# A change to a kernel

A Trainium2 kernel in raw Bass. Each change is traced through the code before it is run; then its result is given, and at the end why.

## The inputs

From the reference program:

~~~python
D_MODEL = 1024
BATCH = 1
SEQ = 512
DEPTH = 2
GRID_W = 64
CTX_LEN = 256
HEAD_DIM = 64
GROUP_W = D_MODEL // 4
A_HEADS = GROUP_W // HEAD_DIM
A_KV = A_HEADS // 2
B_HEADS = GROUP_W // HEAD_DIM
B_KV = B_HEADS // 2
F_CH = 64
F_GROUPS = GROUP_W // F_CH
R_HEADS = GROUP_W // HEAD_DIM
MIX_W = 4 * GROUP_W
Q_BLOCK = 128
WINDOW = 128
RET_CHUNK = 128
ROPE_THETA = 10000.0
FF_DIM = -(-8 * D_MODEL // (3 * 256)) * 256
ALPHA = (2.0 * DEPTH) ** 0.25
BETA = (8.0 * DEPTH) ** -0.25
NORM_EPS = 1e-6
NEG_INF = -1e30
F32 = jnp.float32
SPLITS = (A_HEADS * HEAD_DIM, A_KV * HEAD_DIM, A_KV * HEAD_DIM,
          B_HEADS * HEAD_DIM, B_KV * HEAD_DIM, B_KV * HEAD_DIM,
          F_GROUPS * F_CH,
          GROUP_W, GROUP_W, GROUP_W, GROUP_W)
SPLIT_IDX = tuple(int(i) for i in np.cumsum(SPLITS)[:-1])
IN_W = sum(SPLITS)
kernel_name = 'hybrid_parallel_group_dit_block'
_drawn_inputs = setup_inputs
def setup_inputs(seed: int = 0) -> dict:
    key = jax.random.key(seed)
    ks = jax.random.split(key, 20)
    D = D_MODEL
    def nrm(k, shape, s):
        return jax.random.normal(k, shape, F32) * s
    gamma0 = 1.0 - 2.0 ** (-5.0 - jnp.arange(R_HEADS, dtype=F32))
    decay_logit = jnp.log(gamma0 / (1.0 - gamma0))
    return {
        'x': nrm(ks[0], (BATCH, SEQ, D), 1.0),
        'c': nrm(ks[1], (BATCH, D), 1.0),
        'ctx': nrm(ks[2], (BATCH, CTX_LEN, D), 1.0),
        'c_ctx': nrm(ks[3], (D,), 1.0),
        'w_mod': nrm(ks[4], (DEPTH, D, 6 * D), 0.5 * D ** -0.5),
        'b_mod': nrm(ks[5], (DEPTH, 6 * D), 0.02),
        'w_in': nrm(ks[6], (DEPTH, D, IN_W), D ** -0.5),
        'a_q_norm': 1.0 + nrm(ks[7], (DEPTH, HEAD_DIM), 0.02),
        'a_k_norm': 1.0 + nrm(ks[8], (DEPTH, HEAD_DIM), 0.02),
        'b_sink': nrm(ks[9], (DEPTH, B_HEADS), 0.5),
        'f_mix': nrm(ks[10], (DEPTH, F_GROUPS, F_CH, F_CH), F_CH ** -0.5),
        'r_decay': decay_logit[None, None, :] + nrm(ks[11], (DEPTH, 2, R_HEADS), 0.05),
        'r_gn_w': 1.0 + nrm(ks[12], (DEPTH, GROUP_W), 0.02),
        'w_out': nrm(ks[13], (DEPTH, MIX_W, D), BETA * MIX_W ** -0.5),
        'ln1_w': 1.0 + nrm(ks[14], (DEPTH, D), 0.02),
        'ln1_b': nrm(ks[15], (DEPTH, D), 0.02),
        'w_gate_up': nrm(ks[16], (DEPTH, D, 2 * FF_DIM), D ** -0.5),
        'w_down': nrm(ks[17], (DEPTH, FF_DIM, D), BETA * FF_DIM ** -0.5),
        'ln2_w': 1.0 + nrm(ks[18], (DEPTH, D), 0.02),
        'ln2_b': nrm(ks[19], (DEPTH, D), 0.02),
    }
def setup_inputs(seed=0):
    import zlib
    import numpy as np
    out = dict(_drawn_inputs(seed))
    spreads = {}
    factors = {'ctx': 3.921,
     'c_ctx': 2.954,
     'b_mod': 5.306,
     'a_q_norm': 33.922,
     'a_k_norm': 29.09,
     'b_sink': 25.64,
     'r_gn_w': 51.831}
    for name, (base, spread) in spreads.items():
        noise = np.random.default_rng([zlib.crc32(name.encode()), seed]).standard_normal(out[name].shape)
        drawn = base * np.exp(spread * noise) if base else spread * noise
        out[name] = __import__('jax').numpy.asarray(drawn.astype(out[name].dtype))
    for name, factor in factors.items():
        out[name] = (out[name] * factor).astype(out[name].dtype)
    return out
~~~

## The kernel

This version passes the check below. Parts that the changes do not touch are left out, as marked.

~~~python
from contextlib import ExitStack
import numpy as np
import concourse.bass as bass
from concourse import mybir
ALU = mybir.AluOpType
ACT = mybir.ActivationFunctionType
F32 = mybir.dt.float32
R32 = mybir.dt.float32r
AX = mybir.AxisListType.X
P = 128
D = 1024
DEPTH = 2
CTX, SEQ = 256, 512
TOK = CTX + SEQ
NT = TOK // P
CT = CTX // P
HD = 64
# ... lines 18 to 51 left out
def tables():
    f = np.float32
    t = {"ident": np.eye(P, dtype=f)}
# ... lines 55 to 58 left out
    pos = np.arange(SEQ)
# ... lines 60 to 64 left out
    for name, a in (("rope_grid", grid), ("rope_seq", seq)):
        t[name] = a.reshape(SEQ // P, P, 2, HD).transpose(1, 0, 2, 3).astype(f)
    q, j = np.arange(P)[:, None], np.arange(P)[None, :]
    t["mask"] = np.stack([np.where(j >= q, 0, NEG), np.where(j <= q, 0, NEG)], 1).astype(f)
    t["delta"] = (np.arange(-384, 768)[None, :] - q).astype(f)
    a = 2 * np.pi * (np.outer(np.arange(HD), np.arange(HD)) % HD) / HD
    ch = np.zeros((P, 2, P))
    for g in range(2):
        s = slice(g * HD, g * HD + HD)
        ch[s, 0, s] = np.cos(a) / np.sqrt(HD)
        ch[s, 1, s] = -np.sin(a) / np.sqrt(HD)
    t["chan"] = ch.astype(f)
    for name, n in (("dft_lat", SEQ), ("dft_ctx", CTX)):
# ... lines 78 to 82 left out
def build(nc, x, c, ctx_in, c_ctx, w_mod, b_mod, w_in, a_q_norm, a_k_norm, b_sink, f_mix, r_decay,
          r_gn_w, w_out, ln1_w, ln1_b, w_gate_up, w_down, ln2_w, ln2_b, out):
    tab = {k: nc.inline_tensor(v, name="tab_" + k)[tuple(slice(None) for _ in v.shape)] for k, v in tables().items()}
    stack = ExitStack()
    with stack:
        base = (nc.sbuf_base + 63) // 64 * 64
        at = [base]
        def place(name, shape, dt=F32, offset=None):
            size = int(np.prod(shape[1:])) * 4
            if offset is None:
                offset = at[0]
                at[0] += (size + 31) // 32 * 32
            return nc.alloc_sbuf_tensor_at(name, shape, dt, offset=offset)
        X = place("resid", [P, NT, D])
# ... lines 97 to 106 left out
        PR = at[0]
# ... lines 108 to 110 left out
        qk_attn = {"A": place("qk_A", [P, 3, TOK], offset=PR), "B": place("qk_B", [P, 3, TOK], offset=PR + 12288)}
        v_attn = {"A": place("v_A", [P, NT, P], offset=PR + 9216), "B": place("v_B", [P, NT, P], offset=PR + 21504)}
        q_ret = place("q_ret", [P, 2, TOK], offset=PR + 24576)
        k_ret = place("k_ret", [P, 2, TOK], offset=PR + 30720)
        v_ret = place("v_ret", [P, NT, 256], offset=PR + 36864)
        gate_ret = place("gate_ret", [P, NT, 256], offset=PR + 43008)
        u_four = place("u_four", [P, 2, TOK], offset=PR + 49152)
        post = place("post", [P, 2, 512], offset=PR + 55296)
        rope_grid = place("rope_grid", [P, 4, 2, HD], offset=PR + 60160)
        pre = place("pre", [P, NT, 512], offset=BR)
        tmp1 = place("tmp1", [P, 512], offset=BR + 12288)
# ... lines 122 to 128 stand in the diff
        strip_ctx = place("strip_ctx", [P, 2, 640], offset=BR + 7168)
        decayed = place("decayed", [P, 2, 512], offset=BR + 12288)
        dft_lat = place("dft_lat", [P, 4, 2, 512], offset=PR)
        o_ret = place("o_ret", [P, NT, 256], offset=PR + 16384)
        g_mat = place("g_mat", [P, 2, 256], offset=PR + 22528)
# ... lines 134 to 140 stand in the diff
        silu_g = place("silu_g", [P, 2, TOK], offset=PR + 33792)
        hs_hi = place("hs_hi", [P, 3, TOK], R32, offset=PR + 39936)
        hs_lo = place("hs_lo", [P, 3, TOK], R32, offset=PR + 49152)
        xn = place("xn", [P, 2, D], offset=PR + 39936)
        hbuf = place("hbuf", [P, 2, D], offset=PR + 48128)
        bc = place("bc", [P, 4, D], offset=BR)
        mod_acc_ffn = place("mod_acc_ffn", [P, 2, 2, 512], offset=PR + 39936)
        mod_tmp_ffn = place("mod_tmp_ffn", [P, 512], offset=PR + 48128)
        ident = place("ident", [P, P])
        rope_seq = place("rope_seq", [P, 4, 2, HD])
# ... lines 151 to 153 left out
        qk_w = place("qk_w", [P, 2, HD])
        st = place("st", [P, NT, 34])
        c_row = place("c_row", [2 * KC, P], offset=PR)
        c_silu = place("c_silu", [P, 2, KC])
        mod_col = place("mod_col", [P, 4, KC, 2])
        ssq = place("ssq", [P, NT, 6])
        rms = place("rms", [P, NT, 6])
        sink = place("sink", [P, 4])
        nsink = place("nsink", [P, 4])
        lg_raw = place("lg_raw", [P, 8])
        lg = place("lg", [P, 3, 4])
        rowmax = place("rowmax", [P, 4])
        negmax = place("negmax", [P, 4])
        expsum = place("expsum", [P, 4])
# ... lines 168 to 177 stand in the diff
        ps = stack.enter_context(nc.psum_tensor("ps", [P, 8, 512], F32))
        sems = {}
        def sem(*name):
            key = "_".join(str(n) for n in name)
            if key not in sems:
                sems[key] = stack.enter_context(nc.semaphore(key))
            return sems[key]
# ... lines 185 to 195 left out
        def block_tiles(l, b):
            return tiles_of(l) if b in (2, 4) else ALL
        def pre_count(l, b, n):
            return sum(len(block_tiles(l, a)) for a in range(b)) + n + 1
# ... lines 200 to 217 left out
        for key in ORDER:
            for i, _ in enumerate(MOD_BLOCKS.get(key[1], ())):
# ... lines 220 to 225 left out
        def acc_wait(e, l, seg, p, n, nt, last_slot):
            if n == nt - 1:
                e.wait_ge(ring_used, last_slot + 1)
            else:
                need(e, seg + "_acc", l, p * (nt - 1) + n + 1)
# ... lines 231 to 247 left out
        def attn_items(l):
            items = []
            for g in "AB":
                for t in tiles_of(l):
# ... lines 252 to 255 left out
                    else:
                        keys = [0, 1] + [k for k in (t - 1, t, t + 1) if CT <= k < NT]
# ... lines 258 to 272 left out
        FILL_NO = {item: n for n, item in enumerate(i for l in range(DEPTH)
# ... lines 274 to 276 left out
        POOL_NO = {item: n for n, item in enumerate(i for i in FILL_NO if not on_vector(i))}
# ... lines 278 to 283 left out
        def signals(name, l):
            if isinstance(l, tuple):
                if name == "scale_plus_1":
                    return 1
                if name == "h_half":
                    return 0 if l == (DEPTH - 1, 2) else NT if l[0] == "pre" else 2
                if l[0] == "pre":
                    return 0 if name in ("var1", "sd1") else NT
                return len(tiles_of(l[0]))
            nt, blocks = len(tiles_of(l)), [len(block_tiles(l, b)) for b in range(5)]
            n_attn, n_ret, need_ctx = len(attn_items(l)), len(ret_items(l)), l < DEPTH - 1
            return {
                "win_acc": sum(blocks) - 5, "wout_acc": 2 * (nt - 1), "dn_acc": 4 * (nt - 1),
                "pre_ready": sum(blocks), "post_ready": sum(blocks[:4]), "qk_T": sum(blocks[:4]),
                "qk_read": sum(blocks[:4]), "ssq_ready": NT, "rms_sd": NT, "qkw_in": 32 if l == 0 else 64,
# ... lines 299 to 309 stand in the diff
            }[name]
        def need(e, name, l, n):
            before = NORMS[:NORMS.index(l)] if isinstance(l, tuple) else range(l)
            e.wait_ge(sem(name), n + sum(signals(name, k) for k in before))
        block = stack.enter_context(nc.Block())
        @block.sync
        def _(sp):
# ... lines 317 to 325 left out
            for l, seg in ORDER:
                u0 = UNIT0[(l, seg)]
                if seg in MOD_BLOCKS:
                    for i, b in enumerate(MOD_BLOCKS[seg]):
                        m = BLOCK0[(l, seg)] + i
                        if m >= 2:
                            sp.wait_ge(mod_out, sum(MOD_OUT[MOD_KEYS[m - 2]]))
# ... lines 333 to 363 left out
            for n, t in enumerate(LAT):
# ... lines 365 to 368 left out
        def _(pool):
            def split(g, par, j, n_hi):
                nc.gpsimd.tensor_scalar(ring_hi[:, g % RING, :], stage[:, par, j * 512:(j + 1) * 512], 1.0, 0.0,
                                        ALU.mult, ALU.add).then_inc(w_hi, 1)
                pool.wait_ge(w_hi, n_hi)
                nc.gpsimd.tensor_tensor(ring_lo[:, g % RING, :], stage[:, par, j * 512:(j + 1) * 512],
                                        ring_hi[:, g % RING, :].bitcast(F32), ALU.subtract).then_inc(w_ready, 1)
            def mod_terms(item, k):
# ... lines 377 to 384 left out
                nc.gpsimd.tensor_scalar(tmp if k else acc, stage[:, u % 2, (k % 4) * 512:(k % 4 + 1) * 512],
                                        c_silu[:, 1, k:k + 1], 0.0, ALU.mult, ALU.add).then_inc(mod_product, 1)
# ... lines 387 to 390 left out
            def pads(l):
                items, rets = attn_items(l), ret_items(l)
                need(pool, "qk_read", l, sum(len(block_tiles(l, b)) for b in range(4)))
                for a in range(2):
                    other = slice((1 - a) * HD, (1 - a) * HD + HD)
                    z = nc.gpsimd.memset(padded[other, 2 * a:2 * a + 2, :], 0.0)
                need(pool, "pre_ready", l, pre_count(l, 4, len(block_tiles(l, 4)) - 1))
                for a in range(2):
                    z = nc.gpsimd.memset(q_pad_ret[slice((1 - a) * HD, (1 - a) * HD + HD), a, :], 0.0)
                z.then_inc(sem("pad_zero"), 1)
# ... lines 401 to 403 left out
                for i, (g, t, h, _) in enumerate(items):
# ... lines 405 to 407 left out
                    nc.gpsimd.tensor_scalar(padded[rows, h, :], qk_attn[g][rows, h % 2, t * P:(t + 1) * P], 1.0, 0.0,
                                            ALU.mult, ALU.add).then_inc(sem("q_pad"), 1)
# ... lines 410 to 414 left out
                def ret_pad(h):
# ... lines 416 to 419 left out
                    nc.gpsimd.tensor_scalar(q_pad_ret[rows, h % 2, cols], q_ret[rows, h // 2, cols], 1.0, 0.0,
                                            ALU.mult, ALU.add).then_inc(sem("ret_q_pad"), 1)
# ... lines 422 to 430 left out
            def norm_low(key, n, t):
                c = slice(t * P, (t + 1) * P)
                need(pool, "h_hi", key, n + 1)
                nc.gpsimd.tensor_tensor(act_lo[:, :, c], hbuf[:, n % 2, :].rearrange("p (k t) -> p k t", k=KC),
                                        act_hi[:, :, c].bitcast(F32), ALU.subtract).then_inc(sem("act_ready"), 1)
# ... lines 436 to 467 left out
        def _(pe):
# ... lines 469 to 530 left out
            def transposes(key, n):
                need(pe, "xn_ready", key, n + 1)
                if n > 0:
                    need(pe, "h_ready", key, n)
                    if shared_modulation(key, n - 1):
                        nt = NT if key[0] == "pre" else len(tiles_of(key[0]))
# ... lines 537 to 541 left out
            def project(l):
# ... lines 543 to 545 left out
                def tpose(b, n, t):
# ... lines 547 to 553 left out
                    mm.then_inc(sem("qk_T"), 1)
# ... lines 555 to 666 left out
            def retention(l):
# ... lines 668 to 671 left out
                def scores(i):
                    h, s, lat = items[i]
                    cols = slice(CTX, TOK) if lat else slice(0, CTX)
                    need(pe, "ret_q_pad", l, h + 1)
# ... lines 676 to 682 left out
                def values(i):
# ... lines 684 to 689 left out
                    for a in queries:
                        col = (a if lat else 4 + a) * HD
                        mm = nc.tensor.matmul(ps[:, 2 + h % 2, col:col + HD], decayed[:, i % 2, a * P:(a + 1) * P],
                                              v_ret[:, s, h * HD:(h + 1) * HD], start=(first and a == 0),
# ... lines 694 to 706 left out
            def fourier(l):
# ... lines 708 to 719 left out
                for n, t in enumerate(tiles):
                    if n >= 2:
                        need(pe, "ab_ready", l, n - 1)
# ... lines 723 to 725 left out
                    mm.then_inc(sem("ab_done"), 1)
                need(pe, "ab_ready", l, len(tiles))
# ... lines 728 to 744 left out
                                                      start=(n == 0), stop=(n == 3))
                                n += 1
                        mm.then_inc(sem("four_done"), 1)
                for n, t in enumerate(tiles):
                    need(pe, "y_ret_ready", l, n + 1)
# ... lines 750 to 756 stand in the diff
                nt = len(tiles)
                key = (l, 1)
                g = SLOT0[(l, "wout")]
                need(pe, "y_lo", l, nt)
                need(pe, "four_lo", l, 4 if l < DEPTH - 1 else 2)
                pe.wait_ge(mod_out_read, mod_done(l, "modG"))
                for j in range(8):
                    pe.wait_ge(w_ready, g + 1)
                    for n, t in enumerate(tiles):
                        s = slice(t * P, (t + 1) * P)
                        mm = product(ps[:, t, :], act_hi[:, j, s], act_lo[:, j, s], ring_hi[:, g % RING, :],
                                     ring_lo[:, g % RING, :], j == 0, j == 7)
                        if n == nt - 1:
# ... lines 770 to 774 left out
            def last_pass(l, key, tiles, seg, p, g, m, left, ready):
                nt = len(tiles)
                for n, t in enumerate(tiles):
                    s = slice(t * P, (t + 1) * P)
                    if m == 8:
                        need(pe, seg + "_read", l, (p - 1) * nt + n + 1)
                    for j in range(8):
# ... lines 782 to 788 left out
                        if n == nt - 1:
# ... lines 790 to 794 left out
                if key != (DEPTH - 1, 2):
                    for n in range(max(nt - 4, 0), nt):
                        transposes(key, n)
            def gate_up(l, fh):
# ... lines 799 to 802 left out
                def chunk(g, f, i, slot_base, hid_base, first_pair):
# ... lines 804 to 806 left out
                    for j in range(4):
                        pe.wait_ge(w_ready, slot_base + j)
                        for q in range(2):
                            k = 2 * j + q
                            for gu in range(2):
                                w = slice(q * 256 + gu * P, q * 256 + (gu + 1) * P)
                                wh, wl = ring_hi[:, (g + j) % RING, w], ring_lo[:, (g + j) % RING, w]
                                for r in range(parts):
                                    o = ps[:, bank + 2 * gu + r, 0:width]
                                    s = slice(lo_col + r * width, lo_col + (r + 1) * width)
# ... lines 817 to 829 left out
            def down(l, fh):
                tiles = tiles_of(l)
                nt = len(tiles)
                for dh in range(2):
                    p = 2 * fh + dh
                    n_outer = 3 if p == 3 else HALF
                    for j in range(n_outer):
# ... lines 837 to 840 left out
                        for n, t in enumerate(tiles):
# ... lines 842 to 859 left out
            nc.tensor.transpose(ps[:, 0, 0:2 * KC], c_row[:, :], ident[0:2 * KC, 0:2 * KC]).then_inc(sem("c_T"), 1)
# ... lines 861 to 886 left out
        def _(act):
            a = nc.scalar
            def mod_segment(l, seg):
                for i, b in enumerate(MOD_BLOCKS[seg]):
                    m = BLOCK0[(l, seg)] + i
                    n, k = MOD_OUT[(l, seg, i)]
                    if m >= 2:
                        act.wait_ge(mod_out, sum(MOD_OUT[MOD_KEYS[m - 2]]))
# ... lines 895 to 905 left out
            def mod_rows(item, bank):
                l, seg, i = item
                m = BLOCK0[(l, seg)] + i
                act.wait_ge(mod_out, sum(MOD_OUT[MOD_KEYS[m - 2]]))
# ... lines 910 to 925 left out
            def norm_steps(key, tiles):
                last = key == (DEPTH - 1, 2)
                nt = len(tiles)
# ... lines 929 to 931 left out
                for step in range(nt + 5):
                    for s in (5, 4, 3, 2, 1):
# ... lines 934 to 938 left out
                        if s == 1 and key[0] != "pre":
                            need(act, "var1", key, n + 1)
                            a.activation(st[:, t, 14:15], st[:, t, 13:14], ACT.Sqrt, bias=eps[:, :]).then_inc(sem("sd1"), 1)
                        elif s == 2 and not last:
                            need(act, "var2", key, n + 1)
                            a.activation(st[:, t, 31:32], st[:, t, 30:31], ACT.Sqrt, bias=eps[:, :]).then_inc(sem("sd2"), 1)
                        elif s == 3 and not last:
# ... lines 946 to 948 left out
                            a.activation(xn[:, n % 2, :], X[:, t, :], ACT.Identity, bias=st[:, t, 33:34],
                                         scale=st[:, t, 32:33]).then_inc(sem("xn_ready"), 1)
                        elif s == 4 and not last:
# ... lines 952 to 954 left out
                            for k in range(4 if shared_modulation(key, n) else 0, KC):
                                ins = a.activation(hbuf[:, n % 2, k * P:(k + 1) * P], ps[:, 6 + k // 4, (k % 4) * P:(k % 4 + 1) * P],
                                                   ACT.Identity, bias=mod_col[:, 2 * which, k, stream:stream + 1],
                                                   scale=mod_col[:, 2 * which + 1, k, stream:stream + 1])
# ... lines 959 to 965 left out
            def project(l):
                tp = [0]
                def read_T(b, n, t):
                    need(act, "qk_T", l, tp[0] + 1)
                    src = ps[:, 6 + tp[0] % 2, :].rearrange("p (k t) -> p k t", t=P)
                    s = slice(t * P, (t + 1) * P)
# ... lines 972 to 980 left out
                for b in range(5):
                    if 0 < b < 4:
                        if b == 1:
                            for n, t in enumerate(ALL):
                                need(act, "ssq_ready", l, n + 1)
                                a.activation(rms[:, t, :], ssq[:, t, :], ACT.Sqrt, bias=eps[:, :], scale=1.0 / HD).then_inc(sem("rms_sd"), 1)
                        for n, t in enumerate(block_tiles(l, b - 1)):
                            read_T(b - 1, n, t)
                    tiles = block_tiles(l, b)
                    for n, t in enumerate(tiles):
                        if n == len(tiles) - 1:
                            act.wait_ge(ring_used, win_last_slot(l, b) + 1)
                        else:
                            need(act, "win_acc", l, sum(len(block_tiles(l, q)) - 1 for q in range(b)) + n + 1)
                        if 0 < b < 4:
                            need(act, "post_ready", l, pre_count(l, b - 1, len(block_tiles(l, b - 1)) - 1))
# ... lines 997 to 1005 left out
                        else:
                            ins = a.activation(gate_ret[:, t, :], acc[:, 0:256], ACT.Silu)
                        ins.then_inc(sem("pre_ready"), 1)
                for n, t in enumerate(block_tiles(l, 3)):
                    read_T(3, n, t)
            def attention(l):
                items = attn_items(l)
                total = len(items)
                def probabilities(i):
# ... lines 1015 to 1020 left out
                    if g == "B":
                        a.activation(expsink[:, i % 4:i % 4 + 1], negmax[:, i % 4:i % 4 + 1], ACT.Exp, bias=sink[:, h:h + 1])
                    a.activation(probs[:, i % 3, 0:n], flat[:, 0:n], ACT.Exp, bias=negmax[:, i % 4:i % 4 + 1], scale=0.125,
# ... lines 1024 to 1045 left out
                    if s >= 4 and (s - 4) % 4 == 3 and s - 4 < total:
                        out_hi((s - 4) // 4)
                    i, q = divmod(s, 8)
                    if q in (2, 4) and 0 < i <= len(fill):
                        (mod_rows if q == 2 else mod_columns)(fill[i - 1], 7)
            def retention(l):
# ... lines 1052 to 1071 stand in the diff
                    if need_ctx:
                        a.activation(o_ret[:, 0:CT, h * HD:(h + 1) * HD], src[:, 4:6, :], ACT.Copy, scale=0.125)
                    a.activation(o_ret[:, CT:NT, h * HD:(h + 1) * HD], src[:, 0:4, :], ACT.Copy, scale=0.125).then_inc(sem("o_ret_ready"), 1)
                strips(0)
                strips(1)
                fill = ret_fill(l)
# ... lines 1078 to 1084 left out
                            mod_columns(fill[h], 6)
            def fourier(l):
                need_ctx = l < DEPTH - 1
                tiles = tiles_of(l)
                need(act, "ret_scores", l, len(ret_items(l)))
                act.dma_start(gn_w[:, :], r_gn_w[l].partition_broadcast(P)).then_inc(sem("gn_in"), 16)
# ... lines 1091 to 1104 stand in the diff
                if need_ctx:
                    for ch in range(2):
                        need(act, "four_done", l, 2 + ch + 1)
                        a.activation(act_hi[:, 4 + ch, 0:CTX], ps[:, ch, 0:CTX], ACT.Copy).then_inc(sem("four_hi"), 1)
                for n, t in enumerate(tiles):
# ... lines 1110 to 1117 stand in the diff
            def gate_half(l, fh):
                width, parts = (384, 2) if l < DEPTH - 1 else (512, 1)
                lo_col = 0 if l < DEPTH - 1 else CTX
                g0 = SLOT0[(l, f"gu{fh}")]
                def chunk(e, done, free):
                    act.wait_ge(ring_used, done)
# ... lines 1124 to 1134 left out
            def down_hi(l, fh):
                cols = slice(0 if l < DEPTH - 1 else CTX, TOK)
# ... lines 1137 to 1143 left out
            act.dma_start(sel[:, :], tab["sel"]).then_inc(const_in, 16)
            act.dma_start(ident[:, :], tab["ident"]).then_inc(const_in, 16)
            act.dma_start(rope_seq[:, :, :, :], tab["rope_seq"]).then_inc(const_in, 16)
            act.dma_start(mask[:, :, :], tab["mask"]).then_inc(const_in, 16)
            act.dma_start(rope_grid[:, :, :, :], tab["rope_grid"]).then_inc(const_in, 16)
            act.dma_start(X[:, CT:NT, :], x[0].rearrange("(t p) d -> p t d", p=P)).then_inc(x_in, 16)
# ... lines 1150 to 1158 left out
            for l in range(DEPTH):
                tiles = tiles_of(l)
                nt = len(tiles)
                act.dma_start(qk_w[:, 0, :], a_q_norm[l].partition_broadcast(P)).then_inc(sem("qkw_in"), 16)
                act.dma_start(qk_w[:, 1, :], a_k_norm[l].partition_broadcast(P)).then_inc(sem("qkw_in"), 16)
                if l > 0:
                    act.dma_start(rope_grid[:, :, :, :], tab["rope_grid"]).then_inc(sem("qkw_in"), 16)
                    act.dma_start(rope_seq[:, :, :, :], tab["rope_seq"]).then_inc(sem("qkw_in"), 16)
                act.dma_start(sink[:, :], b_sink[l].partition_broadcast(P)).then_inc(sem("sink_in"), 16)
# ... lines 1168 to 1178 stand in the diff
                act.dma_start(chan[:, :, :], tab["chan"]).then_inc(sem("four_in"), 16)
                need(act, "mix_zero", l, 1)
                for g in range(4):
                    r = slice((g % 2) * HD, (g % 2) * HD + HD)
                    act.dma_start(mix_bd[r, g // 2, r], f_mix[l, g]).then_inc(sem("four_in"), 16)
# ... lines 1184 to 1191 left out
                for i, item in enumerate(ffn_fill(l)):
# ... lines 1193 to 1199 left out
        def _(dve):
            v = nc.vector
            step_no = [0]
            def link(ins):
                step_no[0] += 1
                ins.then_inc(sem("dve_step"), 1)
                dve.wait_ge(sem("dve_step"), step_no[0])
            raised = {}
            def done(ins, name):
                raised[name] = raised.get(name, 0) + 1
                ins.then_inc(sem(name), 1)
                dve.wait_ge(sem(name), raised[name])
            def low(dst, src, high):
                return v.tensor_tensor(dst, src, high.bitcast(F32), ALU.subtract)
            def residual(l, seg, p, n, t, nt, last_slot, half, fresh):
                acc_wait(dve, l, seg, p, n, nt, last_slot)
                y = ps[:, t, :]
                cols = slice(half * 512, half * 512 + 512)
                link(v.tensor_tensor(y, y, bc[:, 0 if t >= CT else 1, cols], ALU.mult))
                if fresh:
                    ins = v.scalar_tensor_tensor(X[:, t, cols], X[:, t, cols], ALPHA, y, ALU.mult, ALU.add)
                else:
                    ins = v.tensor_tensor(X[:, t, cols], X[:, t, cols], y, ALU.add)
                done(ins, seg + "_read")
            def half_stats(t, o, h):
                return v.bn_stats(st[:, t, o + 6 * h:o + 6 * h + 6], X[:, t, h * 512:(h + 1) * 512])
            def variance(t, o, signal):
                done(v.bn_aggr(st[:, t, o + 12:o + 14], st[:, t, o:o + 12]), signal)
            def norm_steps(key, tiles, first):
                last = key == (DEPTH - 1, 2)
                which = 0 if key[1] != 1 else 1
                if not last:
# ... lines 1232 to 1234 left out
                    done(v.tensor_scalar_add(mod_col[:, 2 * which + 1, :, :], mod_col[:, 2 * which + 1, :, :], 1.0), "scale_plus_1")
                for step in range(len(tiles) + 3):
                    for s in (3, 2, 1, 0):
# ... lines 1238 to 1241 left out
                        if s == 3 and not last and shared_modulation(key, n):
# ... lines 1243 to 1246 left out
                            for k in range(4):
                                ins = v.tensor_scalar(hbuf[:, n % 2, k * P:(k + 1) * P], ps[:, 6, k * P:(k + 1) * P],
                                                      mod_col[:, 2 * which + 1, k, stream:stream + 1],
                                                      mod_col[:, 2 * which, k, stream:stream + 1], ALU.mult, ALU.add)
                            done(ins, "h_half")
                        if s == 0 and first:
                            first(n, t)
                            link(half_stats(t, 0, 1))
                            variance(t, 0, "var1")
                        elif s == 1:
                            if first:
                                need(dve, "sd1", key, n + 1)
                                link(v.reciprocal(st[:, t, 15:16], st[:, t, 14:15]))
                                if n == 0:
                                    need(dve, "norm_in", key[0], 32 * key[1])
                                link(v.scalar_tensor_tensor(X[:, t, :], X[:, t, :], st[:, t, 12:13], bc[:, 2, :],
                                                            ALU.subtract, ALU.mult))
                                ins = v.scalar_tensor_tensor(X[:, t, :], X[:, t, :], st[:, t, 15:16], bc[:, 3, :],
                                                             ALU.mult, ALU.add)
# ... lines 1266 to 1277 left out
            def project(l):
# ... lines 1279 to 1283 left out
                def rotate(dst, src, heads, grid, t):
# ... lines 1285 to 1293 left out
                    for s in range(2):
                        ins = v.tensor_tensor(t5[:, :, :, s, :], s5[:, :, :, 1 - s, :],
# ... lines 1296 to 1302 left out
                def arrange(b, n, t):
# ... lines 1304 to 1308 left out
                    if b == 0:
# ... lines 1310 to 1317 left out
                        ins = v.tensor_tensor(dst[:, 256:384].rearrange("p (h d) -> p h d", d=HD),
                                              tmp1[:, 256:384].rearrange("p (h d) -> p h d", d=HD),
                                              qk_w[:, 1:2, :].to_broadcast([P, 2, HD]), ALU.mult)
                        if lat:
                            link(ins)
# ... lines 1323 to 1337 left out
                    done(ins, "post_ready")
                    tp[0] += 1
                need(dve, "qkw_in", l, 32 if l == 0 else 64)
                for b in range(4):
                    tiles = block_tiles(l, b)
                    if b == 0:
                        for n, t in enumerate(tiles):
                            need(dve, "pre_ready", l, n + 1)
                            link(v.tensor_tensor(tmp2[:, 0:384], pre[:, t, 0:384], pre[:, t, 0:384], ALU.mult))
                            done(v.reduce_sum(ssq[:, t, :], tmp2[:, 0:384].rearrange("p (h d) -> p h d", d=HD), AX), "ssq_ready")
                    for n, t in enumerate(tiles):
                        need(dve, "pre_ready", l, pre_count(l, b, n))
                        arrange(b, n, t)
            def mod_terms(item, k):
# ... lines 1352 to 1358 left out
                for o in range(2 if on_vector(item) else 1):
# ... lines 1360 to 1362 left out
                    else:
                        ins = v.scalar_tensor_tensor(acc, w, c_k, acc, ALU.mult, ALU.add)
                done(ins, "mod_partial")
            def attention(l):
# ... lines 1367 to 1369 left out
                def maxima(i):
# ... lines 1371 to 1373 left out
                    m = slice(i % 4, i % 4 + 1)
                    link(v.reduce_max(rowmax[:, m], flat[:, 0:len(keys) * P], AX))
                    if g == "A":
                        ins = v.tensor_scalar_mul(negmax[:, m], rowmax[:, m], -0.125)
                    else:
                        ins = v.tensor_scalar(negmax[:, m], rowmax[:, m], -0.125, nsink[:, h:h + 1], ALU.mult, ALU.min)
                    done(ins, "neg_ready")
                def read_T(i):
# ... lines 1382 to 1386 left out
                    done(v.tensor_copy(probs_T[:, i % 2, 0:n], ps[:, 4, 0:n]), "probs_T_ready")
                def output(i):
                    g, t, h, keys = items[i]
                    m = slice(i % 4, i % 4 + 1)
                    q = i // 4
                    if g == "B":
                        link(v.tensor_tensor(expsum[:, m], expsum[:, m], expsink[:, m], ALU.add))
                    link(v.reciprocal(rden[:, m], expsum[:, m]))
# ... lines 1395 to 1397 left out
                    done(v.tensor_scalar_mul(o_attn[:, q % 2, h * HD:(h + 1) * HD], ps[:, 6, 0:HD],
                                        rden[:, m]), "o_read")
                def out_low(q):
                    g, t, _, _ = items[4 * q]
                    need(dve, "o_hi", l, q + 1)
                    ch = 0 if g == "A" else 2
                    c = slice(t * P, (t + 1) * P)
                    done(low(act_lo[:, ch:ch + 2, c], ps[:, 7, 256:512].rearrange("p (k t) -> p k t", t=P),
# ... lines 1406 to 1411 stand in the diff
                    if s < total:
                        maxima(s)
                    if 2 <= s < total + 2:
                        read_T(s - 2)
                    if 3 <= s < total + 3:
# ... lines 1417 to 1422 left out
            def retention(l):
                items = ret_items(l)
                per = len(items) // 4
                def strip_arg(h):
                    link(v.tensor_scalar_mul(strip[:, h % 2, :], delta[:, 0:896], lg[:, 0, h:h + 1]))
                    done(v.scalar_tensor_tensor(strip[:, h % 2, :], delta[:, 0:896], lg[:, 1, h:h + 1], strip[:, h % 2, :],
                                           ALU.mult, ALU.min), "strip_arg")
                def strip_end(h):
                    need(dve, "strip_exp", l, 3 * (h + 1))
                    v.tensor_tensor(strip[:, h % 2, 384:512], strip[:, h % 2, 384:512], ident[:, :], ALU.add)
                    done(v.tensor_tensor(strip_ctx[:, h % 2, :], strip_ctx[:, h % 2, :], ctx_part[:, :], ALU.add), "strip_ready")
                def decays(h):
                    need(dve, "strip_ready", l, h + 1)
                    for i in range(per * h, per * (h + 1)):
                        _, s, lat = items[i]
                        need(dve, "ret_scores", l, i + 1)
                        if i >= 2:
                            need(dve, "ret_values", l, i - 1)
                        n = SEQ if lat else CTX
                        if lat and s < CT:
                            d = strip_ctx[:, h % 2, P - P * s:P - P * s + n]
                        else:
                            k = s - CT if lat else s
                            d = strip[:, h % 2, 384 - P * k:384 - P * k + n]
                        done(v.tensor_tensor(decayed[:, i % 2, 0:n], ps[:, i % 2, 0:n], d, ALU.mult), "decayed_ready")
# ... lines 1448 to 1463 stand in the diff
                strip_arg(3)
                decays(2)
                strip_end(3)
                decays(3)
# ... lines 1468 to 1497 stand in the diff
                    src, c = (ps[:, 6 + ch, :], slice(CTX, TOK)) if n < 2 else (ps[:, ch, 0:CTX], slice(0, CTX))
                    done(low(act_lo[:, 4 + ch, c], src, act_hi[:, 4 + ch, c]), "four_lo")
                for n, t in enumerate(tiles):
                    need(dve, "y_hi", l, n + 1)
# ... lines 1502 to 1509 stand in the diff
                def chunk(e, j, ready):
                    need(dve, "silu_ready", l, ready)
                    pat = dict(r=parts)
                    done(v.tensor_tensor(hid[:, j, lo_col:TOK].rearrange("p (r n) -> p r n", **pat),
                                    silu_g[:, e, lo_col:TOK].rearrange("p (r n) -> p r n", **pat),
                                    ps[:, 4 * e + 2:4 * e + 2 + parts, 0:width], ALU.mult), "hid_ready")
# ... lines 1516 to 1520 left out
            def down_low(l, fh):
                tiles = tiles_of(l)
                nt = len(tiles)
                cols = slice(0 if l < DEPTH - 1 else CTX, TOK)
                def lows(p, js):
                    for j in js:
                        hi_, lo_ = hid_slot(p, j)
                        need(dve, "hid_hi", l, p * HALF + j + 1)
                        done(low(lo_[:, cols], hid[:, j, cols], hi_[:, cols]), "hid_split")
# ... lines 1530 to 1532 left out
                for n, t in enumerate(tiles):
                    residual(l, "dn", p, n, t, nt, dn_slot(l, p, HALF - 1), 0, fh == 0)
                    if fh == 1:
                        link(half_stats(t, 0, 0))
                lows(p + 1, range(2, HALF))
                if fh == 0:
                    for n, t in enumerate(tiles):
                        residual(l, "dn", p + 1, n, t, nt, dn_slot(l, p + 1, HALF - 1), 1, True)
            link(v.memset(pick[:, :, :], 0.0))
            for o in range(2):
                v.memset(pick[:, o, o:o + 1], 1.0)
            done(v.memset(eps[:, :], EPS), "eps_ready")
# ... lines 1545 to 1548 left out
            for l in range(DEPTH):
                tiles = tiles_of(l)
                nt = len(tiles)
# ... lines 1552 to 1557 left out
                for n, t in enumerate(tiles):
                    residual(l, "wout", 0, n, t, nt, last, 0, True)
                    link(half_stats(t, 0, 0))
                def first_1(n, t):
                    residual(l, "wout", 1, n, t, nt, last + 8, 1, True)
                    need(dve, "wout_read", l, nt + n + 1)
                def first_2(n, t):
                    residual(l, "dn", 3, n, t, nt, dn_slot(l, 3, HALF - 1), 1, False)
                    need(dve, "dn_read", l, 3 * nt + n + 1)
# ... lines 1567 to 1575 left out
_OUTS = [((1, SEQ, D), "float32")]
def kernel(**inputs):
# ... lines 1578 to 1587 left out
    for i, (shape, dtype) in enumerate(_OUTS):
# ... lines 1589 to 1594 left out
~~~

## The check

Each version is built for the chip and then run in the instruction-level simulator with its race detector on. The run must end, and the outputs must be finite and agree with the reference within bounds. A version can fail by a data race, a semaphore race, a deadlock, NaN or inf, wrong values, a read of memory that it has not written, or a refusal by the build. The simulator fills memory that was never written with NaN and refuses most reads of bytes that still belong to an earlier tile. The race detector takes semaphore waits and drains, with what follows from them, as order. Queue order serves between TensorE's matmuls and transposes, except in the row-tile case below; on another engine it does not order a compute instruction's write after an earlier compute instruction's read, whatever the distance. It also counts as data races, when nothing orders them, two engines on one PSUM bank and 32-partition quadrant, reads included; two matmuls from different row tiles of one tiling mode into one bank and quadrant; and two Pool instructions in which different Q7 cores both read or both write the same 16 partitions, the cores being counted from each operand's start partition. A wait on an engine's compute instruction covers its earlier compute instructions. Most reads of SBUF or PSUM bytes last written under another tensor's name are refused, padding included.

## Change 1, to the kernel above

~~~diff
--- before.py
+++ after.py
@@ -122,7 +122,7 @@
         tmp2 = place("tmp2", [P, 512], offset=BR + 14336)
         probs = place("probs", [P, 3, TOK], offset=BR)
         probs_T = place("probs_T", [P, 2, TOK], offset=BR + 9216)
-        o_attn = place("o_attn", [P, 2, 256], offset=PR + 55296)
+        o_attn = place("o_attn", [P, 2, 256], offset=PR + 60160)
         delta = place("delta", [P, 1152], offset=PR + 55296)
         ctx_part = place("ctx_part", [P, 640], offset=PR + 60160)
         strip = place("strip", [P, 2, 896], offset=BR)
@@ -134,7 +134,10 @@
         dft_ctx = place("dft_ctx", [P, 2, 2, 256], offset=HI_END - 2 * TOK * 4)
         chan = place("chan", [P, 2, P], offset=LO_END - 2048)
         mix_bd = place("mix_bd", [P, 2, P], offset=LO_END - 1024)
-        y_ret = place("y_ret", [P, 2, 256], offset=PR + 30720)
+        gst = place("gst", [P, NT, 4, 6], offset=PR + 24576)
+        gmv = place("gmv", [P, NT, 4, 2], offset=PR + 25152)
+        gsd = place("gsd", [P, NT, 4], offset=PR + 25344)
+        grs = place("grs", [P, NT, 4], offset=PR + 25440)
         gn_w = place("gn_w", [P, 256], offset=PR + 32768)
         four_ab = place("four_ab", [P, NT, 512], offset=BR)
         hid = place("hid", [P, HALF, TOK], offset=PR)
@@ -168,10 +171,6 @@
         expsink = place("expsink", [P, 4])
         rden = place("rden", [P, 4])
         eps = place("eps", [P, 1])
-        gst = place("gst", [P, 2, 4, 6])
-        gmv = place("gmv", [P, 2, 4, 2])
-        gsd = place("gsd", [P, 2, 4])
-        grs = place("grs", [P, 2, 4])
         sel = place("sel", [3, 2])
         pick = place("pick", [P, 2, 2])
         assert at[0] <= nc.sbuf_usable_end, at[0]
@@ -299,11 +298,11 @@
                 "scores_ready": n_attn, "neg_ready": n_attn, "probs_ready": n_attn, "probs_T_done": n_attn,
                 "probs_T_ready": n_attn, "probs_T2_ready": sum(len(i[3]) > 4 for i in attn_items(l)),
                 "values_done": n_attn, "o_read": n_attn, "o_T": 2 * nt, "o_hi": 2 * nt, "o_T_lo": 2 * nt,
-                "sink_in": 16, "lg_in": 16, "lg_exp": 1, "pad_zero": 1, "q_pad": n_attn, "ret_q_pad": 4, "lg_ln": 1, "delta_in": 16,
+                "sink_in": 16, "lg_in": 16, "lg_exp": 1, "pad_zero": 1, "q_pad": n_attn, "ret_q_pad": 4, "lg_ln": 1, "lg_set": 1, "delta_in": 16,
                 "ret_scores": n_ret, "decayed_ready": n_ret, "ret_values": n_ret, "o_ret_ready": 4,
                 "strip_arg": 4, "strip_exp": 12, "strip_ready": 4,
                 "four_in": 16 * (7 if need_ctx else 6), "gn_in": 16, "mix_zero": 1, "g_done": 1, "g_ready": 1,
-                "ab_done": nt, "ab_ready": nt, "gvar": nt, "gsd": nt, "y_ret_ready": nt, "y_T": nt, "y_hi": nt,
+                "ab_done": nt, "ab_ready": nt, "gvar": 1, "gsd": 1, "y_ret_ready": nt, "y_T": nt, "y_hi": nt,
                 "y_lo": nt, "four_done": 4 if need_ctx else 2, "four_hi": 4 if need_ctx else 2,
                 "four_lo": 4 if need_ctx else 2, "norm_in": 64, "silu_ready": 2 * HALF, "hid_ready": 2 * HALF,
                 "hid_hi": 4 * HALF, "hid_split": 4 * HALF, "wout_read": 2 * nt, "dn_read": 4 * nt,
@@ -750,7 +749,7 @@
                     if n >= 2:
                         need(pe, "y_lo", l, n - 1)
                     for k in range(2):
-                        mm = nc.tensor.transpose(ps[:, 4 + n % 2, k * P:(k + 1) * P], y_ret[:, n % 2, k * P:(k + 1) * P], ident[:, :])
+                        mm = nc.tensor.transpose(ps[:, 4 + n % 2, k * P:(k + 1) * P], o_ret[:, t, k * P:(k + 1) * P], ident[:, :])
                     mm.then_inc(sem("y_T"), 1)
             def mix_out(l):
                 tiles = tiles_of(l)
@@ -1052,20 +1051,18 @@
                 items = ret_items(l)
                 per = len(items) // 4
                 need_ctx = l < DEPTH - 1
-                need(act, "lg_in", l, 16)
-                a.activation(lg_raw[:, :], lg_raw[:, :], ACT.Exp, scale=-1.0).then_inc(sem("lg_exp"), 1)
-                need(act, "lg_exp", l, 1)
-                a.activation(lg_raw[:, :], lg_raw[:, :], ACT.Ln, bias=1.0).then_inc(sem("lg_ln"), 1)
+                need(act, "lg_set", l, 1)
+                need(act, "delta_in", l, 16)
                 def strips(h):
                     if h >= 2:
                         need(act, "decayed_ready", l, per * (h - 1))
-                    need(act, "strip_arg", l, h + 1)
-                    a.activation(strip[:, h % 2, :], strip[:, h % 2, :], ACT.Exp).then_inc(sem("strip_exp"), 1)
                     a.activation(strip_ctx[:, h % 2, :], delta[:, 512:1152], ACT.Exp, scale=lg[:, 0, h:h + 1]).then_inc(sem("strip_exp"), 1)
                     if h >= 1:
                         need(act, "strip_ready", l, h)
                     a.activation(ctx_part[:, :], delta[:, 384:1024], ACT.Exp, scale=lg[:, 1, h:h + 1],
                                  bias=lg[:, 2, h:h + 1]).then_inc(sem("strip_exp"), 1)
+                    need(act, "strip_arg", l, h + 1)
+                    a.activation(strip[:, h % 2, :], strip[:, h % 2, :], ACT.Exp).then_inc(sem("strip_exp"), 1)
                 def head_out(h):
                     need(act, "ret_values", l, per * (h + 1))
                     src = ps[:, 2 + h % 2, :].rearrange("p (t v) -> p t v", v=HD)
@@ -1091,14 +1088,11 @@
                 need(act, "g_done", l, 1)
                 a.activation(g_mat[:, :, :], ps[:, 4, :].rearrange("p (c n) -> p c n", c=2), ACT.Copy).then_inc(sem("g_ready"), 1)
                 need(act, "ret_values", l, len(ret_items(l)))
-                def group_sd(n):
-                    need(act, "gvar", l, n + 1)
-                    a.activation(gsd[:, n % 2, :], gmv[:, n % 2, :, 1], ACT.Sqrt, bias=eps[:, :]).then_inc(sem("gsd"), 1)
-                group_sd(0)
-                group_sd(1)
                 for n, t in enumerate(tiles):
                     need(act, "ab_done", l, n + 1)
                     a.activation(four_ab[:, t, :], ps[:, 4 + (n + 1) % 2, :], ACT.Copy).then_inc(sem("ab_ready"), 1)
+                need(act, "gvar", l, 1)
+                a.activation(gsd[:, 0:len(tiles), :], gmv[:, 0:len(tiles), :, 1], ACT.Sqrt, bias=eps[:, :]).then_inc(sem("gsd"), 1)
                 for ch in range(2):
                     need(act, "four_done", l, ch + 1)
                     a.activation(act_hi[:, 4 + ch, CTX:TOK], ps[:, 6 + ch, :], ACT.Copy).then_inc(sem("four_hi"), 1)
@@ -1110,8 +1104,6 @@
                     need(act, "y_T", l, n + 1)
                     a.activation(act_hi[:, 6:8, t * P:(t + 1) * P], ps[:, 4 + n % 2, 0:256].rearrange("p (k t) -> p k t", t=P),
                                  ACT.Copy).then_inc(sem("y_hi"), 1)
-                    if n + 2 < len(tiles):
-                        group_sd(n + 2)
             def load_norm(l, w, b):
                 act.dma_start(bc[:, 2, :], w[l].partition_broadcast(P)).then_inc(sem("norm_in"), 16)
                 act.dma_start(bc[:, 3, :], b[l].partition_broadcast(P)).then_inc(sem("norm_in"), 16)
@@ -1168,11 +1160,16 @@
                 act.dma_start(lg_raw[:, :], r_decay[l].rearrange("a b -> (a b)").partition_broadcast(P)).then_inc(sem("lg_in"), 16)
                 project(l)
                 need(act, "sink_in", l, 16)
+                need(act, "lg_in", l, 16)
+                a.activation(lg_raw[:, :], lg_raw[:, :], ACT.Exp, scale=-1.0).then_inc(sem("lg_exp"), 1)
+                need(act, "lg_exp", l, 1)
+                a.activation(lg_raw[:, :], lg_raw[:, :], ACT.Ln, bias=1.0).then_inc(sem("lg_ln"), 1)
                 need(act, "post_ready", l, pre_count(l, 3, NT - 1))
+                need(act, "qk_T", l, sum(len(block_tiles(l, b)) for b in range(4)))
+                act.dma_start(delta[:, :], tab["delta"]).then_inc(sem("delta_in"), 16)
                 attention(l)
                 need(act, "values_done", l, len(attn_items(l)))
                 need(act, "o_T", l, 2 * nt)
-                act.dma_start(delta[:, :], tab["delta"]).then_inc(sem("delta_in"), 16)
                 act.dma_start(dft_lat[:, :, :, :], tab["dft_lat"]).then_inc(sem("four_in"), 16)
                 if l < DEPTH - 1:
                     act.dma_start(dft_ctx[:, :, :, :], tab["dft_ctx"]).then_inc(sem("four_in"), 16)
@@ -1406,6 +1403,10 @@
                         act_hi[:, ch:ch + 2, c]), "o_T_lo")
                 need(dve, "pre_ready", l, pre_count(l, 4, len(block_tiles(l, 4)) - 1))
                 done(v.memset(mix_bd[:, :, :], 0.0), "mix_zero")
+                need(dve, "lg_ln", l, 1)
+                v.tensor_scalar_mul(lg[:, 0, :], lg_raw[:, 0:4], -1.0)
+                v.tensor_copy(lg[:, 1, :], lg_raw[:, 4:8])
+                done(v.tensor_scalar_mul(lg[:, 2, :], lg_raw[:, 4:8], -float(SEQ + P)), "lg_set")
                 need(dve, "sink_in", l, 16)
                 link(v.tensor_scalar_mul(nsink[:, :], sink[:, :], -1.0))
                 for s in range(total + 5):
@@ -1448,16 +1449,12 @@
                         if i // 8 < len(fill):
                             mod_terms(fill[i // 8], i % 8)
                 fill = ret_fill(l)
-                need(dve, "lg_ln", l, 1)
-                v.tensor_scalar_mul(lg[:, 0, :], lg_raw[:, 0:4], -1.0)
-                v.tensor_copy(lg[:, 1, :], lg_raw[:, 4:8])
-                link(v.tensor_scalar_mul(lg[:, 2, :], lg_raw[:, 4:8], -float(SEQ + P)))
                 need(dve, "delta_in", l, 16)
                 strip_arg(0)
+                strip_end(0)
                 strip_arg(1)
-                strip_end(0)
+                decays(0)
                 strip_end(1)
-                decays(0)
                 strip_arg(2)
                 decays(1)
                 strip_end(2)
@@ -1468,30 +1465,28 @@
             def fourier(l):
                 need_ctx = l < DEPTH - 1
                 tiles = tiles_of(l)
-                def group_norm(n):
-                    t = tiles[n]
-                    e = n % 2
-                    v.tensor_tensor(gate_ret[:, t, :], gate_ret[:, t, :], gn_w[:, :], ALU.mult)
-                    for h in range(4):
-                        ins = v.bn_stats(gst[:, e, h, :], o_ret[:, t, h * HD:(h + 1) * HD])
+                def group_norm():
+                    for n, t in enumerate(tiles):
+                        v.tensor_tensor(gate_ret[:, t, :], gate_ret[:, t, :], gn_w[:, :], ALU.mult)
+                        for h in range(4):
+                            ins = v.bn_stats(gst[:, n, h, :], o_ret[:, t, h * HD:(h + 1) * HD])
                     link(ins)
-                    for h in range(4):
-                        ins = v.bn_aggr(gmv[:, e, h, :], gst[:, e, h, :])
+                    for n in range(len(tiles)):
+                        for h in range(4):
+                            ins = v.bn_aggr(gmv[:, n, h, :], gst[:, n, h, :])
                     done(ins, "gvar")
-                    need(dve, "gsd", l, n + 1)
-                    link(v.reciprocal(grs[:, e, :], gsd[:, e, :]))
-                    if n >= 2:
-                        need(dve, "y_T", l, n - 1)
-                    for h in range(4):
-                        c = slice(h * HD, (h + 1) * HD)
-                        ins = v.tensor_scalar(y_ret[:, e, c], o_ret[:, t, c], gmv[:, e, h, 0:1], grs[:, e, h:h + 1],
-                                              ALU.subtract, ALU.mult)
-                    link(ins)
-                    done(v.tensor_tensor(y_ret[:, e, :], y_ret[:, e, :], gate_ret[:, t, :], ALU.mult), "y_ret_ready")
+                    need(dve, "gsd", l, 1)
+                    link(v.reciprocal(grs[:, 0:len(tiles), :], gsd[:, 0:len(tiles), :]))
+                    for n, t in enumerate(tiles):
+                        for h in range(4):
+                            c = slice(h * HD, (h + 1) * HD)
+                            ins = v.tensor_scalar(o_ret[:, t, c], o_ret[:, t, c], gmv[:, n, h, 0:1], grs[:, n, h:h + 1],
+                                                  ALU.subtract, ALU.mult)
+                        link(ins)
+                        done(v.tensor_tensor(o_ret[:, t, :], o_ret[:, t, :], gate_ret[:, t, :], ALU.mult), "y_ret_ready")
                 need(dve, "gn_in", l, 16)
                 need(dve, "o_ret_ready", l, 4)
-                group_norm(0)
-                group_norm(1)
+                group_norm()
                 for n in range(4 if need_ctx else 2):
                     need(dve, "four_hi", l, n + 1)
                     ch = n % 2
@@ -1502,8 +1497,6 @@
                     c = slice(t * P, (t + 1) * P)
                     done(low(act_lo[:, 6:8, c], ps[:, 4 + n % 2, 0:256].rearrange("p (k t) -> p k t", t=P),
                         act_hi[:, 6:8, c]), "y_lo")
-                    if n + 2 < len(tiles):
-                        group_norm(n + 2)
             def up_half(l, fh):
                 width, parts = (384, 2) if l < DEPTH - 1 else (512, 1)
                 lo_col = 0 if l < DEPTH - 1 else CTX
~~~

### Trace

1. Hunks in order.
- `o_attn` moves from PR+55296 to PR+60160 (2048 bytes).
- `y_ret` is gone. `gst`, `gmv`, `gsd` and `grs` grow to NT entries at PR+24576, 25152, 25344 and 25440, and their own space is freed.
- `signals`: `lg_set` is added as 1; `gvar` and `gsd` become 1.
- PE transposes `o_ret[:, t]` instead of `y_ret[:, n % 2]`.
- ACT retention: the Exp and Ln of `lg_raw` leave, waits on `lg_set` and `delta_in` arrive, and the `strip` Exp moves last in `strips`.
- ACT fourier: one Sqrt over all tiles, placed after the `ab_ready` loop.
- ACT main: `lg_raw` work and the `delta` DMA move before `attention`, with a new `qk_T` wait.
- DVE: `lg` is computed in attention, strip calls are reordered, and group norm is batched and in place.

2. Extents. `delta` is 1152*4 = 4608 bytes, PR+55296 to 59904. `post` is PR+55296 to 59392. `rope_grid` and the new `o_attn` are both PR+60160 to 62208. `ctx_part` runs to 62720. `u_four` ends at 55296. Thus `delta` and `o_attn` are disjoint.

3. Can the early `delta` DMA hit live `post` bytes? DVE writes end with `done(ins, "post_ready")`. ACT waits for `pre_count(l, 3, NT - 1)`, which is blocks 0 to 2 plus 6, all of them. PE's transposes raise `qk_T`, and the new wait takes the sum of blocks 0 to 3, the whole layer's count. Both waits precede the DMA. The placements of `padded` and `q_pad_ret` are left out, so nothing is claimed for them.

4. `o_attn` over `rope_grid`. The grid is read by DVE in `rotate`, and each arrange ends in a `done` wait on DVE's own completion, covering earlier reads. The DMA writing the grid is behind `qkw_in` 64 in layer 1; the layer 0 load is at the start. PE reads `o_attn` and raises `o_T`; ACT waits for `o_T` 2*nt before retention writes `ctx_part` there. In layer 1, rope DMAs refill the grid under its own name before reads.

5. The `lg` chain. `lg_raw` is loaded at layer start. ACT waits for `lg_in` 16, runs Exp, waits for `lg_exp`, then runs Ln raising `lg_ln`. DVE waits for `lg_ln`, writes three rows and `done(..., "lg_set")` covers the two unsignalled ones. Could this be circular? DVE gets there after its project work and all `pre_ready`, both from before ACT's Ln; ACT's `post_ready` and `qk_T` waits need only project work. No cycle. Layer 1 rewrites `lg` after layer 0's strip reads, which finished through `strip_exp` and DVE waits.

6. `delta_in` used to carry ACT's `values_done` and `o_T` waits to DVE. What does DVE lose? `strip_arg(0)` writes BR+0 to 3584 and `strip_arg(1)` 3584 to 7168, over `probs`. PE reads `probs` in transposes. The body of DVE `read_T` is partly left out, but its PSUM copy feeds `probs_T_ready`, and PE values follow that; DVE's `o_read` copy consumes bank 6 after PE values, and `out_low` waits on `o_hi`, which follows PE's transpose of the finished `o_attn`. The last `out_low` therefore lies behind all PE attention reads: `o_T` is a later PE instruction, which covers earlier ones. `decayed` over `probs_T` slot 1 is behind `ret_scores` too.

7. ACT now writes `strip_ctx[0]`, BR+7168 to 9728, before waiting for `strip_arg`. These bytes belonged to `probs` slot 2 and `probs_T` slot 0. In the main body ACT has waited for `values_done` over all items and `o_T`. The operands `delta` and `lg` are guarded by the two new waits. Closed.

8. Strip handshakes. Head 0: ACT makes two increments, waits for `strip_arg` 1, makes the third; DVE `strip_end(0)` waits for 3 and raises `strip_ready` 1. ACT `strips(1)` takes that for `ctx_part`, then needs `strip_arg` 2, supplied by the next DVE call. DVE `decays(0)` needs `strip_ready` 1; `strip_end(1)` needs 6. For h=2, ACT needs `decayed_ready` per, then `strip_ready` 2 and `strip_arg` 3; DVE supplies decays(0), end(1), arg(2) in that order. For h=3 it needs 2*per, `strip_ready` 3 and `strip_arg` 4: decays(1), end(2), arg(3). `strip_ctx[h % 2]` is thus rewritten only after `decays(h - 2)`. `head_out`'s place is partly left out, but decays(0) depends on no later strip, and arg(2) still precedes decays(1), as before.

9. Statistics space. 6*4*6*4 = 576, then 192, 96 and 96 bytes reach PR+25536, inside old `q_ret` and past `g_mat`, which ends at 24576. Pool's reads of `q_ret` raise `ret_q_pad`, PE scores wait for it, and DVE waits for `o_ret_ready` 4 behind `ret_values`. Each byte read is first written under the new name: `bn_stats` fills six values, `bn_aggr` two, Sqrt and reciprocal `0:nt`. Layer 1 uses n 0 to 3 consistently.

10. Removed ACT wait on `gvar` before writing `four_ab`, BR+0 to 12288, over `strip` and `strip_ctx`. DVE reads those in `decays`. ACT still executes `need(act, "ret_values", l, len(ret_items(l)))`; PE's value matmuls read `decayed`, which is produced with `decayed_ready`, so the last strip read is complete. This is closed by the retained line, given PE's wait in the unprinted part of `values`.

11. Group norm in place. `link(ins)` after the last `bn_stats` covers reads of `o_ret` and the gate products. `done(ins, "gvar")` covers `bn_aggr`. ACT's Sqrt raises one `gsd`; DVE waits for it, links the reciprocal, and links the four head writes before multiplying. PE waits for `y_ret_ready` n+1 before transposing `o_ret[:, t]`. The dropped `y_T` wait protected only two `y_ret` slots; tiles are now distinct.

12. Cycle in fourier? DVE waits for `gsd`, behind ACT's `ab_done` loop. PE produces that with `ab_ready` from ACT; printed PE lines reach `y_ret_ready` only after `four_done`. DVE gives all y tiles, then `four_lo`, then `y_lo`. At n=2 PE needs `y_lo` 1, which needs `y_hi` 1, and that follows `y_T` 1. It runs through. Banks 4 and 5 are free after PE's full `ab_ready` wait, and `y_hi` before `y_lo` separates ACT and DVE.

13. Later `hid` (PR+0 to 33792) covers `o_ret` and the statistics. DVE has waited for all `y_hi`, hence all PE reads. Operands are SBUF fp32, same partitions, exact in-place patterns; the placed total shrinks by 320 bytes.

14. Weighing: no printed line yields a fault. The riskiest access is ACT's early `strip_ctx` write, closed by `need(act, "values_done", ...)` with `need(act, "o_T", l, 2 * nt)`; the early `delta` load is next, closed by the new `qk_T` wait, with `padded`'s unprinted address as remaining doubt. A pass is expected.

Verdict before the run: it passes the check (chance of passing: 82 in 100).

### Result

The version passed the check.

## Why change 1 passed

A near version failed with a data race:

~~~text
RaceCondition: Single-core race (core 0)
READ(delta_75) without proper synchronization with prior op WRITE(delta_75) that updates delta_in to 16, but this READ only waited on delta_in >= 0. The prior op is SDMA packets on HWDGE queue of Activation (qActDynamicHW) engines 0,1,2,3,4,5,6,7,8,9,10,11,12,13,14,15 (#13 on engine 0).
Prior Instruction I-11530 : ACT DMACopy wait:S[qk_T]>=24 out=[dt.float32@delta_75_set:[[1152, 128], [1, 1152]]] in=[dt.float32@tab_delta_set:[[1152, 128], [1, 1152]]] queue=qActDynamicHW mode=Copy oob_is_err=True cce_op=AluOpType.bypass single_packet=False ant_dge_precooked=True  update:S[delta_in]+=16
[cut]
~~~

From that version to this one:

~~~diff
--- before.py
+++ after.py
@@ -1053,4 +1053,5 @@
                 need_ctx = l < DEPTH - 1
                 need(act, "lg_set", l, 1)
+                need(act, "delta_in", l, 16)
                 def strips(h):
                     if h >= 2:
~~~

The moved load and the reordered `strips` break most easily at ACT's first read of `delta`. ACT now issues `act.dma_start(delta[:, :], tab["delta"])` before `attention(l)`, and `strips(0)` opens with the `strip_ctx` Exp over `delta[:, 512:1152]`, ahead of `need(act, "strip_arg", l, h + 1)`. In the kernel before the change that `strip_arg` wait stood first. DVE reached `strip_arg(0)` only after `need(dve, "delta_in", l, 16)`, so it carried the load's completion to ACT.

The new `need(act, "delta_in", l, 16)` replaces that protection. The near version lacks only this line, and its message reports a read of `delta_75` that "only waited on delta_in >= 0" against write I-11530, the ACT DMA. The reader is not named; likely it is that first `strip_ctx` Exp. The `lg_set` wait, present in both versions, does not help: DVE raises it before its own `delta_in` wait.

The deciding rule is in the message and in the Trainium skill's page on DMA bandwidth and descriptors. A DMA's data has landed only at the full semaphore count, and it runs on separate SDMA engines, so issue from ACT's own queue, even with all of attention in between, does not order it. In layer 1 `need` adds the first layer's 16, so the wait is for 32.

The trace in hindsight. Step 7 decided it: ACT's first operands `delta` and `lg` "are guarded by the two new waits", and the near version's race is what follows without the `delta_in` one. Step 14 ranked the `strip_ctx` write above this read and the load, though the read is where the sibling broke. The recounted extents, the 320 bytes and the strip handshakes agree with the code. Steps 6, 8 and 10 leaned partly on left-out lines in `read_T`, in the placing of `head_out` and in PE `values`; step 3 left the address of `padded` open. The pass settles these doubts for the simulator. The chip was not run.

To carry over. When a reorder puts a read of DMA-loaded data ahead of the handshake that carried the load's completion, check that the reading engine itself waits for the DMA's full count, or for another handshake that carries the load's completion, even when that same engine issued the DMA.
